# A change to a kernel

A Trainium2 kernel in Tile for eight cores. Each change is traced through the code before it is run; then its result is given, and at the end why.

## The inputs

From the reference program:

~~~python
D_MODEL = 1024
BATCH = 1
SEQ = 2048
DEPTH = 1
D_MIX = D_MODEL
ATTN_HEAD_DIM = 64
ATTN_HEADS = (D_MIX // 2) // ATTN_HEAD_DIM
ATTN_WIDTH = ATTN_HEADS * ATTN_HEAD_DIM
DILATED_PATTERNS = ((128, 1), (512, 4), (2048, 16))
ALIBI_MAX_BIAS = 8.0
HGRN_KEY_DIM = 128
HGRN_VAL_DIM = 128
HGRN_HEADS = (D_MIX - ATTN_WIDTH) // HGRN_VAL_DIM
HGRN_WIDTH = HGRN_HEADS * HGRN_VAL_DIM
HGRN_FDIM = HGRN_HEADS * HGRN_KEY_DIM
HGRN_CHUNK = 64
IN_SPLITS = (ATTN_WIDTH, ATTN_WIDTH, ATTN_WIDTH, HGRN_FDIM, HGRN_FDIM, HGRN_FDIM, HGRN_WIDTH, HGRN_WIDTH)
D_IN = 3 * ATTN_WIDTH + 3 * HGRN_FDIM + 2 * HGRN_WIDTH
N_EXPERTS = 16
CAPACITY_FACTOR = 2
D_FF_EXPERT = D_MODEL
NORM_EPS = 1e-6
NEG_INF = -1e30
kernel_name = "hybrid_dilated_attn_hgrn2_ecmoe"
_drawn_inputs = setup_float32
def setup_float32(seed: int = 0) -> dict:
    key = jax.random.key(0)
    ks = jax.random.split(key, 16)
    f32 = jnp.float32
    nrm = lambda k, shape, fan_in: jax.random.normal(k, shape, f32) * (fan_in ** -0.5)
    gain = lambda k, shape: 1.0 + 0.02 * jax.random.normal(k, shape, f32)
    return {
        "x": jax.random.normal(ks[0], (BATCH, SEQ, D_MODEL), f32),
        "norm1_w": gain(ks[1], (DEPTH, D_MODEL)),
        "w_in": nrm(ks[2], (DEPTH, D_MODEL, D_IN), D_MODEL),
        "attn_q_norm_w": gain(ks[3], (DEPTH, ATTN_HEAD_DIM)),
        "attn_k_norm_w": gain(ks[4], (DEPTH, ATTN_HEAD_DIM)),
        "hgrn_lb_fwd": 1.0 + 0.1 * jax.random.normal(ks[5], (DEPTH + 1, HGRN_FDIM), f32),
        "hgrn_lb_bwd": 1.0 + 0.1 * jax.random.normal(ks[6], (DEPTH + 1, HGRN_FDIM), f32),
        "hgrn_out_norm_w": gain(ks[7], (DEPTH, HGRN_VAL_DIM)),
        "w_out": nrm(ks[8], (DEPTH, D_MIX, D_MODEL), D_MIX),
        "norm2_w": gain(ks[9], (DEPTH, D_MODEL)),
        "w_router": nrm(ks[10], (DEPTH, D_MODEL, N_EXPERTS), D_MODEL),
        "w_expert_gate": nrm(ks[11], (DEPTH, N_EXPERTS, D_MODEL, D_FF_EXPERT), D_MODEL),
        "w_expert_up": nrm(ks[12], (DEPTH, N_EXPERTS, D_MODEL, D_FF_EXPERT), D_MODEL),
        "w_expert_down": nrm(ks[13], (DEPTH, N_EXPERTS, D_FF_EXPERT, D_MODEL), D_FF_EXPERT),
    }
def setup_float32(seed=0):
    import zlib
    import numpy as np
    out = dict(_drawn_inputs(seed))
    spreads = {}
    factors = {'norm1_w': 3.321,
     'attn_q_norm_w': 8.0,
     'attn_k_norm_w': 8.0,
     'hgrn_lb_fwd': 8.0,
     'hgrn_lb_bwd': 8.0,
     'hgrn_out_norm_w': 4.904,
     'norm2_w': 3.984}
    for name, (base, spread) in spreads.items():
        noise = np.random.default_rng([zlib.crc32(name.encode()), seed]).standard_normal(out[name].shape)
        drawn = base * np.exp(spread * noise) if base else spread * noise
        out[name] = jnp.asarray(drawn.astype(out[name].dtype))
    for name, factor in factors.items():
        out[name] = (out[name] * factor).astype(out[name].dtype)
    return out
def setup_inputs():
    return {k: jnp.asarray(v).astype(jnp.bfloat16) for k, v in setup_float32(0).items()}
~~~

## The kernel

This version passes the check below. Parts that the changes do not touch are left out, as marked.

~~~python
import numpy as np
import concourse.bass as bass
import concourse.tile as tile
from concourse import mybir
from concourse.kernels.custom_comms import mesh
F32 = mybir.dt.float32
BF = mybir.dt.bfloat16
HF = mybir.dt.float16
I32 = mybir.dt.int32
U32 = mybir.dt.uint32
AF = mybir.ActivationFunctionType
OP = mybir.AluOpType
# ... lines 13 to 16 left out
S = 2048
NB = 16
KC = 8
# ... lines 20 to 28 left out
def kernel(tc, ins, outs):
    nc = tc.nc
    pid = nc.partition_id()
    par = pid % 2
# ... lines 33 to 35 left out
    with es:
        const = es.enter_context(tc.sbuf_pool(name="const", bufs=1))
        longp = es.enter_context(tc.sbuf_pool(name="longp", bufs=1))
        mid = es.enter_context(contextlib.ExitStack())
        mp = mid.enter_context(tc.sbuf_pool(name="mp", bufs=1))
        pr_ = es.enter_context(contextlib.ExitStack())
        wts = pr_.enter_context(tc.sbuf_pool(name="wts", bufs=1, side="right"))
        psA = es.enter_context(tc.psum_pool(name="psA", bufs=4))
        psS = es.enter_context(tc.psum_pool(name="psS", bufs=2))
        psC = es.enter_context(tc.psum_pool(name="psC", bufs=2))
        def pA(name="pa"):
            return psA.tile([128, 512], F32, name=name, tag="a")
        def pS(name="pss"):
            return psS.tile([128, 512], F32, name=name, tag="s")
        def pC(name="pcc"):
            return psC.tile([128, 512], F32, name=name, tag="c")
        onesb = const.tile([128, 128], BF, name="onesb")
        onesh = const.tile([128, 128], HF, name="onesh")
# ... lines 54 to 56 left out
        nc.gpsimd.affine_select(out=ijh[:, 0, :], in_=onesh[:], pattern=[[-1, 128]], compare_op=OP.is_equal,
                                fill=0.0, base=0, channel_multiplier=1)
        nc.gpsimd.affine_select(out=ijh[:, 1, :], in_=onesh[:], pattern=[[1, 128]], compare_op=OP.is_equal,
                                fill=0.0, base=-127, channel_multiplier=1)
        identh = ijh[:, 0, :]
# ... lines 62 to 65 left out
        epst = const.tile([128, 1], F32, name="epst")
# ... lines 67 to 78 left out
        def load_w(name, off, n, eng):
            t = wts.tile([128, KC, n], BF, name="wr_" + name)
            src = w_in[0].rearrange("(k p) c -> p k c", p=128)
# ... lines 82 to 101 left out
        with nc.allow_non_contiguous_dma(reason="small"):
            nc.gpsimd.dma_start(out=lbr[:, 0, :], in_=ins["hgrn_lb_fwd"][:, bass.ds(head * 128, 128)].rearrange("l p -> p l"))
            nc.gpsimd.dma_start(out=lbr[:, 1, :], in_=ins["hgrn_lb_bwd"][:, bass.ds(head * 128, 128)].rearrange("l p -> p l"))
        n1f = const.tile([128, KC], F32, name="n1f")
        nc.vector.tensor_copy(n1f[:], n1[:])
        act = mp
        hg = mp
        kT = act.tile([128, S], HF, name="kT")
        qT = act.tile([128, S], HF, name="qT")
        vT = act.tile([128, S], HF, name="vT")
        qh = hg.tile([128, S], HF, name="qh")
        qp = hg.tile([128, S], HF, name="qp")
        kh = hg.tile([128, S], HF, name="kh")
# ... lines 115 to 121 stand in the diff
        xo = woutp.tile([128, 2, 1024], BF, name="xo")
        hT = wts.tile([128, KC, S], HF, name="hT")
        rden = act.tile([128, S], BF, name="rden")
        num = act.tile([128, S], F32, name="num")
        qkr, msr = rden[:].bitcast(HF), num
        ss = const.tile([128, NB], F32, name="ss")
        rr = const.tile([128, NB], F32, name="rr")
        hpool = pr_.enter_context(tc.sbuf_pool(name="hpool", bufs=3, side="right"))
        tmp = pr_.enter_context(tc.sbuf_pool(name="tmp", bufs=2, side="right"))
        sqj = longp.tile([128, 1024], BF, name="sqj")
        wex = {}
        def load_expert(pool, e, nm):
            t = pool.tile([128, KC, 1024], BF, name=f"we_{nm}{e}")
            nc.sync.dma_start(out=t[:], in_=ins["w_expert_" + nm][0, e].rearrange("(k p) c -> p k c", p=128))
            wex[nm, e] = t
        wqkh = wts.tile([128, KC, 128], HF, name="wqkh")
        wvh = wts.tile([128, KC, 128], HF, name="wvh")
# ... lines 139 to 141 left out
        def scale_w(dst, src):
            n = src.shape[2]
            nc.vector.tensor_tensor(dst, src, n1[:].rearrange("p (k o) -> p k o", o=1).to_broadcast([128, KC, n]), OP.mult)
        def normalise(xt_, sscol, rcol, dst):
            nc.scalar.activation(sqj[:], xt_[:], AF.Square, accum_out=sscol)
            nc.vector.tensor_scalar(rcol, sscol, 1.0 / 1024, EPS, OP.mult, OP.add)
            nc.gpsimd.tensor_tensor(rcol, rcol, mhalf[:], OP.pow)
            nc.vector.tensor_scalar(dst, xt_[:], rcol, None, OP.mult)
        def transpose_block(h, dst, perm, eng):
            pt = psA.tile([128, KC, 128], HF, name="ptr", tag="a")
            for kc in range(KC):
                nc.tensor.transpose(pt[:, kc, :], h[:, kc * 128:(kc + 1) * 128], perm)
            if eng == 0:
                nc.scalar.activation(dst, pt[:], AF.Copy)
            else:
                nc.vector.tensor_copy(dst, pt[:])
# ... lines 158 to 174 left out
        def gate_consts():
            nc.vector.tensor_copy(lbt[:], lbr[:, bass.ds(par, 1), :].rearrange("p a b -> p (a b)"))
            nc.vector.tensor_tensor(lbd[:], lbt[:, 1:2], lbt[:, 0:1], OP.subtract)
            nc.scalar.activation(oml[:], lbd[:], AF.Tanh, scale=0.5)
            nc.vector.tensor_scalar(oml[:], oml[:], 0.5, 0.5, OP.mult, OP.add)
            nc.vector.tensor_scalar(omlh[:, 0:1], oml[:], -0.5, None, OP.mult)
            nc.vector.tensor_scalar(omlh[:, 1:2], oml[:], 0.5, None, OP.mult)
            nc.vector.tensor_scalar(fb[:], oml[:], -0.5, 1.0, OP.mult, OP.add)
            nc.vector.memset(bones[:], 0.0)
            nc.vector.memset(bones[0:64, 0:64], 1.0 / 64)
            nc.vector.memset(bones[64:128, 64:128], 1.0 / 64)
        bpool = mp
        slt = const.tile([128, 8], F32, name="slt")
        slope = const.tile([128, 1], F32, name="slope")
        dist = bpool.tile([128, 256], F32, name="dist")
        dneg = bpool.tile([128, 256], F32, name="dneg")
# ... lines 191 to 196 stand in the diff
                nc.sync.dma_start(out=wqk[64:128, 0:1], in_=ins["attn_k_norm_w"][0].rearrange("(p o) -> p o", o=1))
# ... lines 198 to 203 stand in the diff
                    nc.gpsimd.memset(v_[:, u * 512:(u + 1) * 512], 0.0)
            for t_ in (kT, vT):
                v_ = t_[64:65, :].bitcast(F32)
# ... lines 207 to 212 stand in the diff
            for l in range(7):
                B = 1 << l
                nb = 64 // B
                m = mask[:, 128 + 64 * l: 192 + 64 * l].rearrange("p (b t) -> p b t", t=B)
                nc.gpsimd.affine_select(out=m, in_=m, pattern=[[-2 * B, nb], [0, B]], compare_op=OP.is_ge,
                                        fill=0.0, base=0, channel_multiplier=1)
# ... lines 219 to 224 stand in the diff
            nc.gpsimd.iota(dist[:], pattern=[[1, 256]], base=-64, channel_multiplier=-1, allow_small_or_imprecise_dtypes=True)
            nc.vector.tensor_scalar(dneg[:], dist[:], -1.0, None, OP.mult)
            nc.vector.tensor_tensor(dneg[:], dneg[:], dist[:], OP.min)
            nc.gpsimd.affine_select(out=dneg[:], in_=dneg[:], pattern=[[1, 256]], compare_op=OP.is_ge,
                                    fill=-1e30, base=0, channel_multiplier=-1)
            nc.gpsimd.affine_select(out=dneg[:], in_=dneg[:], pattern=[[-1, 256]], compare_op=OP.is_ge,
                                    fill=-1e30, base=128, channel_multiplier=1)
            for d in (1, 4, 16):
                b = bpool.tile([128, 256], BF, name=f"bias{d}")
                nc.vector.tensor_scalar(b[:], dneg[:], slope[:], float(d), OP.mult, OP.mult)
                bias[d] = b
            nc.vector.tensor_scalar(wqkf[0:64], wqk[0:64, 0:1], 0.125, None, OP.mult)
            nc.vector.tensor_copy(wqkf[64:128], wqk[64:128, 0:1])
        sso = longp.tile([128, 2], F32, name="sso")
# ... lines 239 to 244 stand in the diff
                gate_consts()
            if j == 2:
                scale_w(wfh, wraw["f"][:])
            if j == 3:
                scale_w(whq, wraw["hq"][:])
                scale_w(whi, wraw["hi"][:])
        for c in range(4):
            cs = slice(c * 512, (c + 1) * 512)
            nxt = list(range(4 * c + 4, min(NB, 4 * c + 8)))
            p = proj(wfh, c)
            th = tmp.tile([128, 512], F32, name="th", tag="th")
            nc.scalar.activation(th[:], p[:], AF.Tanh, scale=0.5)
            if nxt:
                block(nxt[0])
            nc.vector.tensor_scalar(kh[:, cs], th[:], omlh[:, 0:1], omlh[:, 1:2], OP.mult, OP.add)
            nc.vector.tensor_scalar(fl[0][:, cs], th[:], omlh[:, 1:2], fb[:], OP.mult, OP.add)
            p = proj(whq, c)
            nc.scalar.activation(qh[:, cs], p[:], AF.Silu)
            if nxt:
                block(nxt[1])
            if c == 0:
                scale_w(wqkh[:, :, 0:64], wraw["q"][:])
                scale_w(wqkh[:, :, 64:128], wraw["k"][:])
                scale_w(wvh[:, :, 0:64], wraw["v"][:])
                scale_w(wvh[:, :, 64:128], wraw["v"][:])
            nc.vector.tensor_tensor(qp[:, cs], qh[:, cs], fl[0][:, cs], OP.mult)
            pv = pA("pv")
            for jj in range(4):
                j = 4 * c + jj
                for kc in range(KC):
                    nc.tensor.matmul(pv[:, jj * 128:(jj + 1) * 128], hT[:, kc, j * 128:(j + 1) * 128], whi[:, kc, :],
                                     start=(kc == 0), stop=(kc == KC - 1))
            nc.scalar.activation(vh[:, 4 * c:4 * c + 4, :].rearrange("p a b -> p (a b)"), pv[:], AF.Copy)
# ... lines 278 to 290 stand in the diff
            nc.vector.tensor_copy(qkr[:, cs], p[:])
# ... lines 292 to 329 stand in the diff
        _dbg(tc, "kh0", kh[:])
        _dbg(tc, "f7", fl[7][:])
        pr_.close()
# ... lines 333 to 433 stand in the diff
                    pt = psS.tile([128, 8, 128], HF, name="pvt", tag="s")
                    for i in range(8):
                        ti = g * 8 + i
                        r, n = ti // npr, ti % npr
                        nc.tensor.transpose(pt[:, i, :], vv[:, r, n * 128:(n + 1) * 128], identh)
                    nc.scalar.activation(vd[d][:, g * 8:(g + 1) * 8, :], pt[:, :, 0:66], AF.Copy)
                    yield
            tiles = {}
            for d in (1, 4, 16):
                L = S // d
                npr = L // 128
                tl = []
                for r in range(d):
                    for n in range(npr):
                        lo, hi = max(0, 128 * n - 64), min(L, 128 * n + 192)
                        tl.append((r, n, lo, hi, lo - (128 * n - 64)))
                tiles[d] = tl
            mx = {}
            for d in (16, 4, 1):
# ... lines 453 to 457 left out
                while i < NB:
# ... lines 459 to 461 left out
                    while len(grp) < per and i + len(grp) < NB:
# ... lines 463 to 467 left out
                        grp.append(o)
# ... lines 469 to 472 left out
                    bb = bias[d][:, c0:c0 + w].rearrange("p (o b) -> p o b", o=1).to_broadcast([128, n, w])
                    nc.tensor.matmul(pv, identb[:], bb, start=True, stop=False, skip_group_check=True)
                    for gi, ti in enumerate(grp):
                        r, nn, lo, hi, _ = tl[ti]
                        nc.tensor.matmul(pv[:, gi, :], sub(qT, d, r, nn * 128, nn * 128 + 128), sub(kT, d, r, lo, hi),
                                         start=False, stop=True, skip_group_check=True)
                    if n == 1:
                        o = mx[d][:, grp[0]:grp[0] + 1]
                    else:
                        st = grp[1] - grp[0]
                        o = mx[d][:, grp[0]:grp[-1] + 1:st]
# ... lines 484 to 501 stand in the diff
            e4 = mpool.tile([128, 4], BF, name="e4")
            e4f = mpool.tile([128, 4], F32, name="e4f")
            nc.vector.tensor_reduce(e4f[:], identb[:].rearrange("p (b r) -> p r b", r=4), AX.X, OP.add)
            nc.vector.tensor_copy(e4[:], e4f[:])
            r1 = mpool.tile([128, 16, 16], BF, name="r1")
            nc.vector.tensor_tensor(r1[:], mx[1][:].rearrange("p (j o) -> p j o", o=1).to_broadcast([128, 16, 16]),
                                    e1[:].rearrange("p (o r) -> p o r", o=1).to_broadcast([128, 16, 16]), OP.mult)
            r4 = mpool.tile([128, 4, 4, 4], BF, name="r4")
            m4v = mx[4][:].rearrange("p (r n) -> p n r", n=4)
            for n in range(4):
                nc.vector.tensor_tensor(r4[:, n], m4v[:, n:n + 1, :].to_broadcast([128, 4, 4]),
                                        e4[:].rearrange("p (a o) -> p a o", o=1).to_broadcast([128, 4, 4]), OP.mult)
            pj = pS("pj")
            for j in range(16):
                nc.tensor.matmul(pj[:, 0:16], bs1[:, 128 - 8 * j:256 - 8 * j], r1[:, j, :], start=(j == 0), stop=(j == 15))
            pj4 = pC("pj4")
            for n in range(4):
                nc.tensor.matmul(pj4[:, 0:16], bs4[:, 128 - 32 * n:256 - 32 * n], r4[:, n].rearrange("p a b -> p (a b)"),
# ... lines 520 to 528 stand in the diff
                for i in range(4):
                    nc.tensor.matmul(pr[:, i * 128:(i + 1) * 128], mz[:, g * 4 + i, :], identb[:], start=True, stop=True)
                nc.scalar.activation(qT[64:65, :].rearrange("p (i r) -> p r i", r=16)[:, g * 4:(g + 1) * 4, :],
                                     pr[64:65, :].rearrange("p (r i) -> p r i", r=4), AF.Copy, scale=-1.0)
            _dbg(tc, "qT2", qT[:])
            yield
            first = True
            for d in (16, 4, 1):
                tl = tiles[d]
                npr = NB // d
                acc = {}
                started = {}
                def flush(ci, d=d):
                    nonlocal first
                    p = acc.pop(ci)
                    if d == 16:
                        dst = num[0:65, :].rearrange("p (l r) -> p r l", r=16)[:, 4 * ci:4 * ci + 4, :]
                        src = p[0:65, :].rearrange("p (r l) -> p r l", r=4)
                    elif d == 4:
                        dst = num[0:65, :].rearrange("p (l r) -> p r l", r=4)[:, ci, :]
                        src = p[0:65, :]
                    else:
                        dst = num[0:65, ci * 512:(ci + 1) * 512]
                        src = p[0:65, :]
                    if d == 16:
# ... lines 554 to 559 stand in the diff
                    grp = list(range(i, i + per))
                    i += per
                    ps = pS("psB_")
                    offs = []
                    off = 0
                    for ti in grp:
                        offs.append(off)
                        off += tl[ti][3] - tl[ti][2]
                    first_mm = True
                    for gi, ti in enumerate(grp):
                        r, nn, lo, hi, c0 = tl[ti]
                        w = hi - lo
                        nc.tensor.matmul(ps[:, offs[gi]:offs[gi] + w], identb[:], bias[d][:, c0:c0 + w], start=first_mm, stop=False,
                                         skip_group_check=True)
                        first_mm = False
                    for gi, ti in enumerate(grp):
                        r, nn, lo, hi, c0 = tl[ti]
                        w = hi - lo
                        nc.tensor.matmul(ps[:, offs[gi]:offs[gi] + w], sub(kT, d, r, nn * 128, nn * 128 + 128), sub(qT, d, r, lo, hi),
# ... lines 579 to 581 left out
                    for gi, ti in enumerate(grp):
# ... lines 583 to 585 left out
                        while a < hi:
                            g0 = r * L + a
                            ci = g0 // 512
# ... lines 589 to 595 left out
                            nc.tensor.matmul(acc[ci][0:65, cc0:cc0 + b - a], vd[d][:, ti, 0:65],
                                             pt[:, offs[gi] + a - lo:offs[gi] + b - lo], start=st, stop=True, skip_group_check=True)
                            a = b
                        for ci in sorted(acc):
                            end = (ci + 1) * 512
                            if d == 1:
                                last = min(NB - 1, 4 * ci + 4)
                            else:
                                last = 4 * ci + 3
                            if ti >= last:
                                flush(ci)
                    yield
        def merge(a, b, na, nb):
            pend = [a, b]
            while pend:
                for g_, n_ in ((a, na), (b, nb)):
# ... lines 612 to 644 stand in the diff
        mxp = mxs.enter_context(tc.sbuf_pool(name="mxp", bufs=1, reuse_waits="tile"))
        mixT = mxp.tile([128, 8, 256], HF, name="mixT")
        gA = ghA[:].rearrange("p (h two) t -> p h two t", two=2)
        oS = mxp.tile([128, 4, 256], F32, name="oS")
        nc.vector.tensor_tensor(oS[:], gA[:, :, 0, :], gA[:, :, 1, ::-1], OP.add)
        sqo = mxp.tile([128, 4, 256], BF, name="sqo")
        nc.scalar.activation(sqo[:], oS[:], AF.Square)
        ones128 = tl_.tile([128, 128], BF, name="ones128")
        nc.gpsimd.memset(ones128[:], 1.0 / 128)
        wonf = tl_.tile([128, 1], F32, name="wonf")
        nc.vector.tensor_copy(wonf[:], won[:])
        ro = mxp.tile([128, 4, 256], F32, name="ro")
        for u in range(2):
            p = pA("pmo")
            nc.tensor.matmul(p[:], ones128[:], sqo[:, 2 * u:2 * u + 2, :].rearrange("p a b -> p (a b)"), start=True, stop=True)
            rv = ro[:, 2 * u:2 * u + 2, :].rearrange("p a b -> p (a b)")
            nc.scalar.activation(rv, p[:], AF.Ln, bias=epst[:])
            nc.scalar.activation(rv, rv, AF.Exp, scale=-0.5)
        nc.vector.scalar_tensor_tensor(oS[:], oS[:], wonf[:], ro[:], OP.mult, OP.mult)
# ... lines 664 to 687 left out
        pl = pA("pl")
# ... lines 689 to 749 left out
        nc.gpsimd.affine_select(out=ut[:], in_=onesb[:], pattern=[[1, 128]], compare_op=OP.is_gt, fill=0.0, base=0,
                                channel_multiplier=-1)
        zer = tl_.tile([128, 16], F32, name="zer")
        nc.vector.memset(zer[:], 0.0)
        def prefix(src, nm):
# ... lines 755 to 762 left out
            pos = tl_.tile([128, 2, 16], F32, name="pos" + nm)
# ... lines 764 to 766 left out
        posb, _ = prefix(sel[:, 1].rearrange("p e j -> p (e j)"), "b")
        _, inca = prefix(sel[:, 0].rearrange("p e j -> p (e j)"), "a")
# ... lines 769 to 775 left out
        pos, _ = prefix(keep[:].rearrange("p e j -> p (e j)"), "k")
# ... lines 777 to 789 left out
        ohp = es.enter_context(tc.sbuf_pool(name="ohp", bufs=4, reuse_waits="tile"))
        idx = tl_.tile([128, 2, 2], U32, name="idx")
        idxs = tl_.tile([128, 2, 2], U32, name="idxs")
        gate = tl_.tile([128, 2, 2], F32, name="gate")
# ... lines 794 to 811 left out
        gp = es.enter_context(tc.sbuf_pool(name="gp", bufs=2, reuse_waits="tile"))
# ... lines 813 to 834 left out
        def down(e, dh):
# ... lines 836 to 839 left out
                    nc.tensor.matmul(p[:], hid[e][:, f, hf * 128:(hf + 1) * 128], wex["down", e][:, f, dh * 512:(dh + 1) * 512],
                                     start=(f == 0), stop=(f == 7))
# ... lines 842 to 871 left out
        xpl = es.enter_context(tc.sbuf_pool(name="xpl", bufs=3, side="right", reuse_waits="tile"))
# ... lines 873 to 879 left out
~~~

## The check

Each version is built for the chip and then run in the instruction-level simulator with its race detector on. The run must end, and the outputs must be finite and agree with the reference within bounds. A version can fail by a data race, a semaphore race, a deadlock, NaN or inf, wrong values, a read of memory that it has not written, or a refusal by the build. The simulator fills memory that was never written with NaN and refuses most reads of bytes that still belong to an earlier tile. Tile gives a tile its slot at its first write; tiles of one tag take their slots in the order in which the code first writes them, while other ready work may be reordered; a deadlock over slots is found when the kernel is built.

## Change 1, to the kernel above

~~~diff
--- before.py
+++ after.py
@@ -115,7 +115,6 @@
         fl = [hg.tile([128, S >> l], F32, name=f"f{l}") for l in range(8)]
         vh = hg.tile([128, NB, 128], HF, name="vh")
         woutp = longp
-        wout = woutp.tile([128, 8, 1024], BF, name="wout")
         wgt = wts.tile([128, KC, 512], BF, name="wgt")
         wrt = woutp.tile([128, KC, 16], BF, name="wrt")
         n2b = woutp.tile([128, 1024], BF, name="n2b")
@@ -191,6 +190,9 @@
         bias = {}
         mask = bpool.tile([128, 576], HF, name="mask")
         wqkf = const.tile([128, 1], F32, name="wqkf")
+        def after_x(*aps):
+            for ap in aps:
+                nc.gpsimd.tensor_copy(ap, rr[0:1, NB - 1:NB])
         def consts_a():
             with nc.allow_non_contiguous_dma(reason="small"):
                 nc.sync.dma_start(out=wqk[0:64, 0:1], in_=ins["attn_q_norm_w"][0].rearrange("(p o) -> p o", o=1))
@@ -198,6 +200,9 @@
                 nc.sync.dma_start(out=won[:], in_=ins["hgrn_out_norm_w"][0].rearrange("(p o) -> p o", o=1))
             nc.gpsimd.affine_select(out=identb[:], in_=onesb[:], pattern=[[-1, 128]], compare_op=OP.is_equal,
                                     fill=0.0, base=0, channel_multiplier=1)
+            for t_ in (kT, qT, vT):
+                v_ = t_[64:65, :].bitcast(F32)
+                after_x(v_[:, 0:1], v_[:, 512:513])
             for t_ in (kT, qT, vT):
                 v_ = t_[64:128, :].bitcast(F32)
                 for u in range(2):
@@ -207,6 +212,7 @@
                 for u in range(2):
                     nc.gpsimd.memset(v_[:, u * 512:(u + 1) * 512], ONE_PAIR)
         def consts_b():
+            after_x(mask[0:1, 0:1])
             nc.gpsimd.memset(mask[:], 1.0)
             nc.gpsimd.affine_select(out=mask[:, 0:128], in_=mask[:, 0:128], pattern=[[-1, 128]], compare_op=OP.is_equal,
                                     fill=0.0, base=0, channel_multiplier=1)
@@ -219,6 +225,7 @@
                 nc.gpsimd.affine_select(out=m, in_=m, pattern=[[2 * B, nb], [0, B]], compare_op=OP.is_ge,
                                         fill=0.0, base=B - 1, channel_multiplier=-1)
         def consts_c():
+            after_x(slt[0:1, 0:1], dist[0:1, 0:1])
             for i in range(8):
                 nc.gpsimd.memset(slt[:, i:i + 1], 2.0 ** (-(i + 1)))
             nc.vector.tensor_copy(slope[:], slt[:, bass.ds(pid, 1)])
@@ -239,6 +246,132 @@
         rro = longp.tile([128, 2], F32, name="rro")
         hTo = wts.tile([128, KC, 256], HF, name="hTo")
         wgh = wgt[:].bitcast(HF)
+        at5 = [hg.tile([128, 8, 64], HF, name=f"at5{h}") for h in range(2)]
+        at6 = [hg.tile([128, 8, 64], HF, name=f"at6{h}") for h in range(2)]
+        bs1 = mp.tile([128, 256], BF, name="bs1")
+        bs4 = mp.tile([128, 256], BF, name="bs4")
+        mz = mp.tile([128, 16, 128], BF, name="mz")
+        def consts_d():
+            for t_ in at5 + at6:
+                v_ = t_[:].rearrange("p a b -> p (a b)").bitcast(F32)
+                after_x(v_[0:1, 0:1])
+                nc.gpsimd.memset(v_, 0.0)
+            for u in range(2):
+                v_ = mz[:].rearrange("p a b -> p (a b)").bitcast(F32)[:, u * 512:(u + 1) * 512]
+                after_x(v_[0:1, 0:1])
+                nc.gpsimd.memset(v_, 0.0)
+            after_x(bs1[0:1, 0:1], bs4[0:1, 0:1])
+            nc.gpsimd.memset(bs1[:], 1.0)
+            nc.gpsimd.affine_select(out=bs1[:], in_=bs1[:], pattern=[[-16, 256]], compare_op=OP.is_ge, fill=0.0,
+                                    base=16 * 128, channel_multiplier=1)
+            nc.gpsimd.affine_select(out=bs1[:], in_=bs1[:], pattern=[[16, 256]], compare_op=OP.is_ge, fill=0.0,
+                                    base=15 - 16 * 128, channel_multiplier=-1)
+            nc.gpsimd.memset(bs4[:], 1.0)
+            nc.gpsimd.affine_select(out=bs4[:], in_=bs4[:], pattern=[[-4, 256]], compare_op=OP.is_ge, fill=0.0,
+                                    base=4 * 128, channel_multiplier=1)
+            nc.gpsimd.affine_select(out=bs4[:], in_=bs4[:], pattern=[[4, 256]], compare_op=OP.is_ge, fill=0.0,
+                                    base=3 - 4 * 128, channel_multiplier=-1)
+        sbA = longp.tile([128, 8, 256], BF, name="sbA")
+        spool = mid.enter_context(tc.sbuf_pool(name="spool", bufs=8))
+        atp = mid.enter_context(tc.sbuf_pool(name="atp", bufs=2))
+        vd = {}
+        mpool = mp
+        state = {}
+        def hgrn(h, pH):
+            if h == 0:
+                state["f"] = spool.tile([128, 128], F32, name="stf", tag="stf", bufs=3)
+                nc.vector.memset(state["f"][:], 0.0)
+                state["h"] = spool.tile([128, 128], BF, name="sth", tag="sth")
+                nc.vector.memset(state["h"][:], 0.0)
+            if True:
+                hs = slice(h * 1024, (h + 1) * 1024)
+                atd = atp.tile([128, 8, 128], HF, name="atd", tag="atd")
+                atl = []
+                for g in range(2):
+                    pd = pH("pd")
+                    for i in range(4):
+                        c = h * 8 + g * 4 + i
+                        ts_ = slice(c * 128, (c + 1) * 128)
+                        nc.tensor.matmul(pd[:, i * 128:(i + 1) * 128], kh[:, ts_], qh[:, ts_], start=True, stop=True)
+                    nc.vector.tensor_tensor(atd[:, g * 4:(g + 1) * 4, :], pd[:].rearrange("p (c t) -> p c t", t=128),
+                                            mask[:, 0:128].rearrange("p (o t) -> p o t", o=1).to_broadcast([128, 4, 128]), OP.mult)
+                    yield
+                for l in range(7):
+                    B = 1 << l
+                    pl = pH("plev")
+                    for i in range(8):
+                        ts_ = slice((h * 8 + i) * 128, (h * 8 + i + 1) * 128)
+                        qv = qp[:, ts_].rearrange("p (b two t) -> p b two t", two=2, t=B)[:, :, 1, :]
+                        nc.tensor.matmul(pl[:, i * 64:(i + 1) * 64].rearrange("p (b t) -> p b t", t=B), kh[:, ts_], qv,
+                                         start=True, stop=True)
+                    qv = qp[:, hs].rearrange("p (b two t) -> p b two t", two=2, t=B)[:, :, 1, :]
+                    kv = kh[:, hs].rearrange("p (b two t) -> p b two t", two=2, t=B)[:, :, 0, :]
+                    nblk = 1024 // (2 * B)
+                    w = 1024 >> l
+                    fv = fl[l][:, h * w:(h + 1) * w].rearrange("p (b two) -> p b two", two=2)
+                    nc.vector.tensor_tensor(qv, qv, fv[:, :, 0:1].to_broadcast([128, nblk, B]), OP.mult)
+                    nc.gpsimd.tensor_tensor(kv, kv, fv[:, :, 1:2].to_broadcast([128, nblk, B]), OP.mult)
+                    plv = pl[:].rearrange("p (c t) -> p c t", t=64)
+                    if l < 5:
+                        at = atp.tile([128, 8, 64], HF, name="at", tag=f"at{l}")
+                        nc.vector.tensor_tensor(at[:], plv, mask[:, 128 + 64 * l:192 + 64 * l].rearrange("p (o t) -> p o t", o=1)
+                                                .to_broadcast([128, 8, 64]), OP.mult)
+                    elif l == 5:
+                        at = at5[h]
+                        nc.scalar.activation(at[0:32, :, 0:32], plv[0:32, :, 0:32], AF.Copy)
+                        nc.scalar.activation(at[64:96, :, 32:64], plv[64:96, :, 32:64], AF.Copy)
+                    else:
+                        at = at6[h]
+                        nc.scalar.activation(at[0:64], plv[0:64], AF.Copy)
+                    atl.append(at)
+                    yield
+                pkt = pH("pkt")[:].bitcast(HF).rearrange("p (c t) -> p c t", t=128)
+                for i in range(8):
+                    nc.tensor.transpose(pkt[:, i, :], kh[:, (h * 8 + i) * 128:(h * 8 + i + 1) * 128], identh)
+                ktk = atp.tile([128, 8, 128], HF, name="ktk", tag="ktk", bufs=1)
+                nc.scalar.activation(ktk[:], pkt, AF.Copy)
+                yield
+                for g in range(2):
+                    pu = pH("pu")
+                    for i in range(4):
+                        c = h * 8 + g * 4 + i
+                        nc.tensor.matmul(pu[:, i * 128:(i + 1) * 128], ktk[:, g * 4 + i, :], vh[:, c, :], start=True, stop=True)
+                    yield
+                    po = pH("po")
+                    for i in range(4):
+                        c = h * 8 + g * 4 + i
+                        ts_ = slice(c * 128, (c + 1) * 128)
+                        oc = po[:, i * 128:(i + 1) * 128]
+                        nc.tensor.matmul(oc, vh[:, c, :], atd[:, g * 4 + i, :], start=(i == 0), stop=False, skip_group_check=True)
+                        for l in range(7):
+                            B = 1 << l
+                            o = oc.rearrange("p (b two t) -> p b two t", two=2, t=B)[:, :, 1, :]
+                            nc.tensor.matmul(o, vh[:, c, :], atl[l][:, g * 4 + i, :].rearrange("p (b t) -> p b t", t=B),
+                                             start=False, stop=False, skip_group_check=True)
+                        nc.tensor.matmul(oc, state["h"][:], qp[:, ts_], start=False, stop=True, skip_group_check=True)
+                        if c < NB - 1:
+                            prv = state["f"]
+                            stf = state["f"] = spool.tile([128, 128], F32, name="stf", tag="stf", bufs=3)
+                            nc.vector.scalar_tensor_tensor(stf[:], prv[:], fl[7][:, c:c + 1], pu[:, i * 128:(i + 1) * 128],
+                                                           OP.mult, OP.add)
+                            sth = state["h"] = spool.tile([128, 128], BF, name="sth", tag="sth")
+                            nc.scalar.activation(sth[:], stf[:], AF.Copy)
+                        yield
+                    for u in range(2):
+                        j = h * 4 + g * 2 + u
+                        pos = par * (7 - 2 * j) + j
+                        nc.scalar.activation(sbA[:, bass.ds(pos, 1), :].rearrange("p a b -> p (a b)"), po[:, u * 256:(u + 1) * 256], AF.Copy)
+                    yield
+        def take(g_, n_):
+            for _ in range(n_):
+                next(g_, None)
+        h0 = hgrn(0, pC)
+        sg = longp.tile([128, 4, 256], HF, name="sg")
+        def qk_norm(cs):
+            nc.scalar.activation(msr[:, cs], msr[:, cs], AF.Ln, bias=epst[:])
+            nc.scalar.activation(msr[:, cs], msr[:, cs], AF.Exp, scale=-0.5)
+            nc.vector.scalar_tensor_tensor(kT[0:64, cs], qkr[64:128, cs], wqkf[64:128], msr[64:128, cs], OP.mult, OP.mult)
+            nc.vector.scalar_tensor_tensor(qT[0:64, cs], qkr[0:64, cs], wqkf[0:64], msr[0:64, cs], OP.mult, OP.mult)
         for j in range(4):
             block(j)
             if j == 1:
@@ -278,13 +411,33 @@
             if nxt:
                 block(nxt[2])
             if c == 2:
-                for t_ in (xo[0:1, 0, 0:1], wgt[0:1, 0, 0:1], wout[0:1, 0, 0:1], wrt[0:1, 0, 0:1], n2b[0:1, 0:1]):
+                for t_ in (xo[0:1, 0, 0:1], wgt[0:1, 0, 0:1], wrt[0:1, 0, 0:1], n2b[0:1, 0:1]):
                     nc.gpsimd.tensor_copy(t_, xts[NB - 1][0:1, 0:1])
                 nc.sync.dma_start(out=xo[:], in_=x[0, bass.ds(pid * 256, 256), :].rearrange("(t p) d -> p t d", p=128))
                 nc.sync.dma_start(out=wgt[:], in_=w_in[0].rearrange("(k p) c -> p k c", p=128)[:, :, 3584:4096])
-                nc.sync.dma_start(out=wout[:], in_=ins["w_out"][0].rearrange("(k p) c -> p k c", p=128))
                 nc.sync.dma_start(out=wrt[:], in_=ins["w_router"][0].rearrange("(k p) c -> p k c", p=128))
                 nc.sync.dma_start(out=n2b[:], in_=ins["norm2_w"][0:1, :].to_broadcast([128, 1024]))
+            for l in range(7):
+                w = 512 >> l
+                src = fl[l][:, c * w:(c + 1) * w].rearrange("p (b two) -> p b two", two=2)
+                nc.vector.tensor_tensor(fl[l + 1][:, c * (w // 2):(c + 1) * (w // 2)], src[:, :, 0], src[:, :, 1], OP.mult)
+            if c == 3:
+                for t in range(2):
+                    h = hpool.tile([128, 1024], HF, name="h", tag="h")
+                    normalise(xo[:, t, :], sso[:, t:t + 1], rro[:, t:t + 1], h[:])
+                    transpose_block(h, hTo[:, :, t * 128:(t + 1) * 128], identh, 1)
+                scale_w(wgh, wgt[:])
+                take(h0, 6)
+                for g2 in range(2):
+                    p = pA("pg")
+                    for u in range(2):
+                        hh = g2 * 2 + u
+                        for kc in range(KC):
+                            nc.tensor.matmul(p[:, u * 256:(u + 1) * 256], wgh[:, kc, hh * 128:(hh + 1) * 128], hTo[:, kc, :],
+                                             start=(kc == 0), stop=(kc == KC - 1))
+                    nc.scalar.activation(sg[:, 2 * g2:2 * g2 + 2, :].rearrange("p a b -> p (a b)"), p[:], AF.Silu)
+                nc.scalar.preload_act_table_set("natural_log_exp_and_others")
+                qk_norm(slice(0, 1536))
             p = proj(wqkh, c)
             sq = tmp.tile([128, 512], BF, name="sq", tag="sq")
             nc.scalar.activation(sq[:], p[:], AF.Square)
@@ -292,38 +445,20 @@
             if nxt:
                 block(nxt[3])
             p = proj(wvh, c)
-            nc.scalar.activation(vT[0:64, cs], p[0:64, :], AF.Copy)
             pm = pS("pms")
             nc.tensor.matmul(pm[:], bones[:], sq[:], start=True, stop=True)
             nc.scalar.activation(msr[:, cs], pm[:], AF.Copy)
-            for l in range(7):
-                w = 512 >> l
-                src = fl[l][:, c * w:(c + 1) * w].rearrange("p (b two) -> p b two", two=2)
-                nc.vector.tensor_tensor(fl[l + 1][:, c * (w // 2):(c + 1) * (w // 2)], src[:, :, 0], src[:, :, 1], OP.mult)
+            if c == 3:
+                qk_norm(cs)
+            nc.scalar.activation(vT[0:64, cs], p[0:64, :], AF.Copy)
             if c == 0:
                 consts_a()
             if c == 1:
                 consts_b()
-            if c == 3:
+                consts_d()
+            if c == 2:
                 consts_c()
-                for t in range(2):
-                    h = hpool.tile([128, 1024], HF, name="h", tag="h")
-                    normalise(xo[:, t, :], sso[:, t:t + 1], rro[:, t:t + 1], h[:])
-                    transpose_block(h, hTo[:, :, t * 128:(t + 1) * 128], identh, 1)
-                scale_w(wgh, wgt[:])
-        sg = longp.tile([128, 4, 256], HF, name="sg")
-        for g2 in range(2):
-            p = pA("pg")
-            for u in range(2):
-                hh = g2 * 2 + u
-                for kc in range(KC):
-                    nc.tensor.matmul(p[:, u * 256:(u + 1) * 256], wgh[:, kc, hh * 128:(hh + 1) * 128], hTo[:, kc, :],
-                                     start=(kc == 0), stop=(kc == KC - 1))
-            nc.scalar.activation(sg[:, 2 * g2:2 * g2 + 2, :].rearrange("p a b -> p (a b)"), p[:], AF.Silu)
-        nc.scalar.activation(msr[:], msr[:], AF.Ln, bias=epst[:])
-        nc.scalar.activation(msr[:], msr[:], AF.Exp, scale=-0.5)
-        nc.vector.scalar_tensor_tensor(qT[0:64, :], qkr[0:64, :], wqkf[0:64], msr[0:64, :], OP.mult, OP.mult)
-        nc.vector.scalar_tensor_tensor(kT[0:64, :], qkr[64:128, :], wqkf[64:128], msr[64:128, :], OP.mult, OP.mult)
+                take(h0, 6)
         _dbg(tc, "qT", qT[:])
         _dbg(tc, "kT", kT[:])
         _dbg(tc, "vh", vh[:])
@@ -333,101 +468,20 @@
         wpool1 = es.enter_context(tc.sbuf_pool(name="wpool1", bufs=1, side="right", reuse_waits="tile"))
         w0s = es.enter_context(contextlib.ExitStack())
         wpool0 = w0s.enter_context(tc.sbuf_pool(name="wpool0", bufs=1, side="right", reuse_waits="tile"))
-        for pl_, e_, nm_ in ((wpool0, 0, "gate"), (wpool0, 0, "up"), (wpool0, 0, "down"), (wpool1, 1, "gate")):
-            load_expert(pl_, e_, nm_)
-        sbA = longp.tile([128, 8, 256], BF, name="sbA")
-        spool = mid.enter_context(tc.sbuf_pool(name="spool", bufs=8))
-        atp = mid.enter_context(tc.sbuf_pool(name="atp", bufs=2))
-        ptp = mid.enter_context(tc.sbuf_pool(name="ptp", bufs=3))
-        stf = hg.tile([128, 128], F32, name="stf")
-        vd = {}
-        mpool = mp
-        def hgrn():
-            nc.vector.memset(stf[:], 0.0)
-            sth = spool.tile([128, 128], BF, name="sth", tag="sth")
-            nc.vector.memset(sth[:], 0.0)
-            for h in range(2):
-                hs = slice(h * 1024, (h + 1) * 1024)
-                atd = atp.tile([128, 8, 128], HF, name="atd", tag="atd")
-                atl = []
-                for g in range(2):
-                    pd = pA("pd")
-                    for i in range(4):
-                        c = h * 8 + g * 4 + i
-                        ts_ = slice(c * 128, (c + 1) * 128)
-                        nc.tensor.matmul(pd[:, i * 128:(i + 1) * 128], kh[:, ts_], qh[:, ts_], start=True, stop=True)
-                    nc.vector.tensor_tensor(atd[:, g * 4:(g + 1) * 4, :], pd[:].rearrange("p (c t) -> p c t", t=128),
-                                            mask[:, 0:128].rearrange("p (o t) -> p o t", o=1).to_broadcast([128, 4, 128]), OP.mult)
-                    yield
-                for l in range(7):
-                    B = 1 << l
-                    pl = pA("plev")
-                    for i in range(8):
-                        ts_ = slice((h * 8 + i) * 128, (h * 8 + i + 1) * 128)
-                        qv = qp[:, ts_].rearrange("p (b two t) -> p b two t", two=2, t=B)[:, :, 1, :]
-                        nc.tensor.matmul(pl[:, i * 64:(i + 1) * 64].rearrange("p (b t) -> p b t", t=B), kh[:, ts_], qv,
-                                         start=True, stop=True)
-                    qv = qp[:, hs].rearrange("p (b two t) -> p b two t", two=2, t=B)[:, :, 1, :]
-                    kv = kh[:, hs].rearrange("p (b two t) -> p b two t", two=2, t=B)[:, :, 0, :]
-                    nblk = 1024 // (2 * B)
-                    w = 1024 >> l
-                    fv = fl[l][:, h * w:(h + 1) * w].rearrange("p (b two) -> p b two", two=2)
-                    nc.vector.tensor_tensor(qv, qv, fv[:, :, 0:1].to_broadcast([128, nblk, B]), OP.mult)
-                    nc.gpsimd.tensor_tensor(kv, kv, fv[:, :, 1:2].to_broadcast([128, nblk, B]), OP.mult)
-                    plv = pl[:].rearrange("p (c t) -> p c t", t=64)
-                    if l < 5:
-                        at = atp.tile([128, 8, 64], HF, name="at", tag=f"at{l}")
-                        nc.vector.tensor_tensor(at[:], plv, mask[:, 128 + 64 * l:192 + 64 * l].rearrange("p (o t) -> p o t", o=1)
-                                                .to_broadcast([128, 8, 64]), OP.mult)
-                    elif l == 5:
-                        at = at5[h]
-                        nc.scalar.activation(at[0:32, :, 0:32], plv[0:32, :, 0:32], AF.Copy)
-                        nc.scalar.activation(at[64:96, :, 32:64], plv[64:96, :, 32:64], AF.Copy)
-                    else:
-                        at = at6[h]
-                        nc.scalar.activation(at[0:64], plv[0:64], AF.Copy)
-                    atl.append(at)
-                    yield
-                pkt = psA.tile([128, 8, 128], HF, name="pkt", tag="a")
-                for i in range(8):
-                    nc.tensor.transpose(pkt[:, i, :], kh[:, (h * 8 + i) * 128:(h * 8 + i + 1) * 128], identh)
-                ktk = atp.tile([128, 8, 128], HF, name="ktk", tag="ktk", bufs=1)
-                nc.scalar.activation(ktk[:], pkt[:], AF.Copy)
-                yield
-                for g in range(2):
-                    pu = pA("pu")
-                    for i in range(4):
-                        c = h * 8 + g * 4 + i
-                        nc.tensor.matmul(pu[:, i * 128:(i + 1) * 128], ktk[:, g * 4 + i, :], vh[:, c, :], start=True, stop=True)
-                    yield
-                    po = pA("po")
-                    for i in range(4):
-                        c = h * 8 + g * 4 + i
-                        ts_ = slice(c * 128, (c + 1) * 128)
-                        oc = po[:, i * 128:(i + 1) * 128]
-                        nc.tensor.matmul(oc, vh[:, c, :], atd[:, g * 4 + i, :], start=(i == 0), stop=False, skip_group_check=True)
-                        for l in range(7):
-                            B = 1 << l
-                            o = oc.rearrange("p (b two t) -> p b two t", two=2, t=B)[:, :, 1, :]
-                            nc.tensor.matmul(o, vh[:, c, :], atl[l][:, g * 4 + i, :].rearrange("p (b t) -> p b t", t=B),
-                                             start=False, stop=False, skip_group_check=True)
-                        nc.tensor.matmul(oc, sth[:], qp[:, ts_], start=False, stop=True, skip_group_check=True)
-                        if c < NB - 1:
-                            nc.vector.scalar_tensor_tensor(stf[:], stf[:], fl[7][:, c:c + 1], pu[:, i * 128:(i + 1) * 128],
-                                                           OP.mult, OP.add)
-                            sth = spool.tile([128, 128], BF, name="sth", tag="sth")
-                            nc.scalar.activation(sth[:], stf[:], AF.Copy)
-                        yield
-                    for u in range(2):
-                        j = h * 4 + g * 2 + u
-                        pos = par * (7 - 2 * j) + j
-                        nc.scalar.activation(sbA[:, bass.ds(pos, 1), :].rearrange("p a b -> p (a b)"), po[:, u * 256:(u + 1) * 256], AF.Copy)
-                    yield
+        ptp = mid.enter_context(tc.sbuf_pool(name="ptp", bufs=3, reuse_waits="tile"))
+        wout = wpool1.tile([128, 8, 1024], BF, name="wout")
+        nc.sync.dma_start(out=wout[:], in_=ins["w_out"][0].rearrange("(k p) c -> p k c", p=128))
+        for nm_ in ("gate", "up", "down"):
+            load_expert(wpool0, 0, nm_)
+        sbB = longp.tile([64, 8, 256], BF, name="sbB")
+        rdh = rden[:].bitcast(HF)
+        for u in range(4):
+            nc.gpsimd.memset(rden[:].bitcast(F32)[:, u * 256:(u + 1) * 256], 0.0)
         def sub(t, d, r, a, b):
             return t[:].rearrange("p (l r) -> p r l", r=d)[:, r, a:b]
         def attn():
             for d in (1, 4, 16):
-                vd[d] = mp.tile([128, NB, 66], HF, name=f"v{d}")
+                vd[d] = ptp.tile([128, NB, 66], HF, name=f"v{d}", bufs=1)
                 vv = vT[:].rearrange("p (l r) -> p r l", r=d)
                 npr = NB // d
                 for g in range(2):
@@ -484,18 +538,6 @@
                     nc.vector.tensor_reduce(o, pv, AX.X, OP.max)
                     yield
             e1 = mpool.tile([128, 16], BF, name="e1")
-            bs1 = mpool.tile([128, 256], BF, name="bs1")
-            nc.gpsimd.memset(bs1[:], 1.0)
-            nc.gpsimd.affine_select(out=bs1[:], in_=bs1[:], pattern=[[-16, 256]], compare_op=OP.is_ge, fill=0.0,
-                                    base=16 * 128, channel_multiplier=1)
-            nc.gpsimd.affine_select(out=bs1[:], in_=bs1[:], pattern=[[16, 256]], compare_op=OP.is_ge, fill=0.0,
-                                    base=15 - 16 * 128, channel_multiplier=-1)
-            bs4 = mpool.tile([128, 256], BF, name="bs4")
-            nc.gpsimd.memset(bs4[:], 1.0)
-            nc.gpsimd.affine_select(out=bs4[:], in_=bs4[:], pattern=[[-4, 256]], compare_op=OP.is_ge, fill=0.0,
-                                    base=4 * 128, channel_multiplier=1)
-            nc.gpsimd.affine_select(out=bs4[:], in_=bs4[:], pattern=[[4, 256]], compare_op=OP.is_ge, fill=0.0,
-                                    base=3 - 4 * 128, channel_multiplier=-1)
             e1f = mpool.tile([128, 16], F32, name="e1f")
             nc.vector.tensor_reduce(e1f[:], identb[:].rearrange("p (b r) -> p r b", r=16), AX.X, OP.add)
             nc.vector.tensor_copy(e1[:], e1f[:])
@@ -520,9 +562,6 @@
                                  start=(n == 0), stop=(n == 3))
             mj = mpool.tile([128, 16], F32, name="mj")
             nc.vector.tensor_tensor(mj[:], pj[:, 0:16], mx[16][:], OP.max)
-            mz = mpool.tile([128, 16, 128], BF, name="mz")
-            for u in range(2):
-                nc.gpsimd.memset(mz[:].rearrange("p a b -> p (a b)").bitcast(F32)[:, u * 512:(u + 1) * 512], 0.0)
             nc.vector.tensor_tensor(mz[:, :, 64], pj4[:, 0:16], mj[:], OP.max)
             for g in range(4):
                 pr = pS("pr")
@@ -554,6 +593,17 @@
                         nc.scalar.activation(dst, src, AF.Copy)
                     else:
                         nc.vector.tensor_tensor(dst, dst, src, OP.add)
+                if d == 1:
+                    cs = slice(ci * 512, (ci + 1) * 512)
+                    nc.scalar.activation(num[64:65, cs], num[64:65, cs], AF.Ln)
+                    nc.scalar.activation(rdh[64:65, cs], num[64:65, cs], AF.Exp, scale=-1.0)
+                    pr = pA("pden")
+                    nc.tensor.matmul(pr[:], onesh[:], rdh[:, cs], start=True, stop=True)
+                    for u in range(2):
+                        j = 2 * ci + u
+                        pos = par * (7 - 2 * j) + j
+                        nc.vector.tensor_tensor(sbB[:, bass.ds(pos, 1), :].rearrange("p a b -> p (a b)"),
+                                                num[0:64, j * 256:(j + 1) * 256], pr[0:64, u * 256:(u + 1) * 256], OP.mult)
                 per = 4 if d == 16 else 2
                 i = 0
                 while i < NB:
@@ -612,33 +662,23 @@
                     for _ in range(n_):
                         if g_ in pend and next(g_, "end") == "end":
                             pend.remove(g_)
-        at5 = [hg.tile([128, 8, 64], HF, name=f"at5{h}") for h in range(2)]
-        at6 = [hg.tile([128, 8, 64], HF, name=f"at6{h}") for h in range(2)]
-        for t_ in at5 + at6:
-            nc.gpsimd.memset(t_[:].rearrange("p a b -> p (a b)").bitcast(F32), 0.0)
-        merge(hgrn(), attn(), 1, 1)
+        h1 = hgrn(1, pA)
+        at_ = attn()
+        def seq():
+            yield from h0
+            yield from h1
+        merge(seq(), at_, 1, 2)
         _dbg(tc, "qT2", qT[:])
         _dbg(tc, "sbA", sbA[:])
         ghA = longp.tile([128, 8, 256], BF, name="ghA")
         mesh.tile_mesh_alltoall_device(tc, ghA[:], sbA[:], replica_groups=ALL)
-        nc.scalar.activation(num[64:65, :], num[64:65, :], AF.Ln)
-        nc.gpsimd.memset(rden[:], 0.0)
-        nc.scalar.activation(rden[64:65, :], num[64:65, :], AF.Exp, scale=-1.0)
-        sbB = longp.tile([64, 8, 256], BF, name="sbB")
-        for c in range(4):
-            pr = pA("pden")
-            nc.tensor.matmul(pr[:], onesb[:], rden[:, c * 512:(c + 1) * 512], start=True, stop=True)
-            for u in range(2):
-                j = 2 * c + u
-                pos = par * (7 - 2 * j) + j
-                nc.vector.tensor_tensor(sbB[:, bass.ds(pos, 1), :].rearrange("p a b -> p (a b)"),
-                                        num[0:64, j * 256:(j + 1) * 256], pr[0:64, u * 256:(u + 1) * 256], OP.mult)
         _dbg(tc, "sbB", sbB[:])
         ghB = longp.tile([64, 8, 256], BF, name="ghB")
         mesh.tile_mesh_alltoall_device(tc, ghB[:], sbB[:], replica_groups=ALL)
         mid.close()
         tl_ = es.enter_context(tc.sbuf_pool(name="tl", bufs=1, reuse_waits="tile"))
         tmp = es.enter_context(tc.sbuf_pool(name="tmp2", bufs=2, reuse_waits="tile"))
+        load_expert(tl_, 1, "gate")
         load_expert(tl_, 1, "up")
         load_expert(tl_, 1, "down")
         mxs = es.enter_context(contextlib.ExitStack())
~~~

### Trace

1. The diff, hunk by hunk.
 - `wout` leaves `woutp`.
 - `after_x` is new: a GpSimd copy from `rr[0:1, NB - 1:NB]`. `consts_a`, `consts_b` and `consts_c` call it on `kT`, `qT`, `vT`, `mask`, `slt`, `dist`.
 - `consts_d`, `at5`, `at6`, `bs1`, `bs4`, `mz`, `sbA`, `spool`, `atp`, `hgrn(h, pH)`, `take`, `sg`, `qk_norm` move up or are new.
 - In the `c` loop the `fl` products move before `proj(wqkh, c)`, six steps of `h0` are taken twice at `c == 3`, and `qk_norm` runs in two parts. `consts_d` runs at `c == 1`, `consts_c` at `c == 2`.
 - After `pr_.close()`, `wout` goes to `wpool1` and `ptp` holds `v{d}`; `rden` is cleared.
 - `flush` divides by the denominator for `d == 1`; `merge` runs `seq()` against `at_`.
 - Expert 1's gate weights go to `tl_`.

2. First trips of the `h0` generator. `take(h0, 6)` yields after `pd` for g=0 and g=1 and after levels 0 to 3. It reads `kh`, `qh`, `qp` at columns 0:1024, written at c=0 and c=1, and `mask`, written at c=1. Is `fl[l]` ready for h=0? Level l reads `fl[l][:, 0:1024 >> l]`; trips c=0 and c=1 each write `512 >> l` of those columns. All bytes have a writer before the read.

3. The second `take(h0, 6)` covers levels 4, 5 and 6, then `pkt`, `pu` and `po`. `at5[0]` and `at6[0]` are cleared by `consts_d` at c=1, and their ScalarE copies write the used sub-blocks later. `vh[:, 0:8, :]` comes from c=0 and c=1. `state["h"]` is cleared at the first step. These reads close.

4. PSUM slots of tag "c" (two). Can `pu` and `po` block each other? In one g, `pu` is held until the last `scalar_tensor_tensor` and `po` until its copies to `sbA`. That is two of two, and the next `pu` takes the slot of a tile whose readers precede it. The remaining four steps of `h0` finish in `merge` while `at_` is still at its `vd` transposes on tag "s", before `pj4` takes tag "c". No cycle appears.

5. `stf` now rotates over three slots of tag "stf". Each update reads `prv` and writes a new tile, so two are live at once, and 2 < 3. `h1` continues from `state`, since `seq()` runs `h0` to its end first. This closes by the generator order.

6. `qk_norm(slice(0, 1536))` at c=3. `msr` and `qkr` for columns 0:1536 are written at c=0, 1 and 2. `wqkf` comes from `consts_c` at c=2, and `wqk` from `consts_a` at c=0. The last quarter runs after its own `msr` copy. Each tensor and pointer-scalar input of one instruction starts at the same partition, 64 or 0, so the quadrant rule has nothing to catch.

7. `rdh` and the `d == 1` flush. `rden` is cleared as four F32 pieces of 256, which is 1024 words or 2048 halves: the whole row. `qkr` has the same bytes, and its last readers are the `qk_norm` calls before. Only row 64 of `rdh` then gets 1/den, so `onesh.T @ rdh` broadcasts row 64. Does `num` at `cs` have all three patterns? The `d == 1` add precedes the new block only if the block belongs after it; the printed hunk's place is between `flush`'s add and `per = 4`, at the indentation of the flush body. The add comes first. fp16 1/den is in range where den is at least about 1, which the max subtraction gives.

8. Moved weights. `wex["gate", 1]` is now loaded into `tl_`, after `mid.close()`, with the key unchanged. `wout` in `wpool1` keeps its name and 16 KiB, and replaces the 16 KiB gate tile there. The space total with `atp` and `spool` live beside `wts` cannot be formed from the printed lines.

9. `after_x` reads `rr[0:1, 15:16]`. Who writes column 15 before each call? The printed writer is `normalise(xt_, sscol, rcol, dst)`: VectorE writes `rcol`, then GpSimd applies the power. The body of `block` lies in left-out lines; the tile `rr` of `NB` columns and the per-tile `rcol` suggest that `block(j)` writes column j.

10. Trips of `block`. Before the loop, j=0 to 3. At c=0, `nxt` = [4, 5, 6, 7]; at c=1, [8, 9, 10, 11]; at c=2, [12, 13, 14, 15]; at c=3, empty. So `block(15)` is first called at c=2 as `nxt[3]`.

11. Calls of `after_x`. `consts_a` runs at the end of c=0, when blocks 0 to 7 have been written. `consts_b` and `consts_d` run at the end of c=1, after blocks 0 to 11. `consts_c` runs at the end of c=2, after block 15. Thus the calls in `consts_a`, `consts_b` and `consts_d` read column 15 ahead of its writer in program order.

12. Could an order of execution rescue it? The dependency is taken from program order: a read coded before the write gets no wait on that write; the write instead must come after the read. So the copy at c=0 cannot see the value of block 15. No printed line sets `rr` as a whole. The older hold in the c=2 code copies from `xts[NB - 1]`, a loaded tile, not from `rr`.

13. Does the copied value reach an output? In `consts_a` the copies go to words 0 and 512 of row 64 of `kT`, `qT`, `vT`, and memsets of `[64:128]` cover them. `mask[0:1, 0:1]` and the `at5`, `mz`, `bs1`, `bs4` words are likewise overwritten. A NaN would therefore vanish before any arithmetic. The fault is the read itself: column 15 of `rr` holds unwritten bytes, which the check counts as a failure.

14. Weighing. The nested generator, the PSUM slots and the denominator path close. The space sum stays open. The earliest fault met is the read of `rr[0:1, 15:16]` by `after_x` in `consts_a` at c=0; it holds on every schedule, since its only printed kind of writer is coded two trips later. What remains uncertain is the unseen body of `block`: a version that fills all of `rr` early would close it. The forecast is a read of memory never written.

Verdict before the run: it reads memory that it has not written, or goes out of bounds (chance of passing: 36 in 100).

### Result

The version read memory that it had not written, or went out of bounds.

~~~text
concourse.bass_interp.WorkerFailure: Worker process crashed during simulation: 1 (exit code 1), 2 (exit code 1), 3 (exit code 1), 4 (exit code 1), 6 (exit code 1), 7 (exit code 1), 8 (exit code 1)
Worker 1 raised RuntimeError: Attempt to read data for sbuf tensor rr_195 (id: 53) accessed memory that's uninitialized
(The other workers' errors are in this exception's `raised`, and on stderr.)
~~~

## Trying a fix

Steps 9 to 14 found this: the message's `rr_195` is `rr`, whose column 15 `after_x` reads at c=0 and c=1. The hold needs a written column. Likely `block(j)` writes column j, so `4 * c + 7` names the newest: 7, 11, then 15.

~~~diff
--- before.py
+++ after.py
@@ -193,5 +193,5 @@
         def after_x(*aps):
             for ap in aps:
-                nc.gpsimd.tensor_copy(ap, rr[0:1, NB - 1:NB])
+                nc.gpsimd.tensor_copy(ap, rr[0:1, 4 * c + 7:4 * c + 8])
         def consts_a():
             with nc.allow_non_contiguous_dma(reason="small"):
~~~

All `after_x` calls come after `block(4 * c + 7)` of their own trip, so each copy likely reads a written column and waits for it. No tile or byte is added. The column rests on the left-out body of `block`. The first fault hid everything later in the run, so also whether the `d == 1` division fills all of `sbB` after its adds. That keeps the chance moderate. Chance of passing: 66 in 100.

The patched version produced NaN or inf.

~~~text
concourse.bass_interp.WorkerFailure: Worker process crashed during simulation: 1 (exit code 1), 2 (exit code 1), 3 (exit code 1), 4 (exit code 1), 5 (exit code 1), 6 (exit code 1), 7 (exit code 1), 8 (exit code 1)
Worker 1 raised bass_rust.NonfiniteError: dt.float32@num_193_set+132608:[[2048, 1], [1, 512]]_acted has 280 nonfinite elements, 54.6875%
(The other workers' errors are in this exception's `raised`, and on stderr.)
~~~

### A second try, on top of the first

The first fault is gone: no read of `rr` is reported, and another fault that it hid now shows. The message names `num` at 132608, which is 64 * 2048 + 1536: row 64, columns 1536:2048, so ci = 3. Its activation leaves 280 of 512 elements nonfinite. `if d == 1:` is indented as `def flush`, outside its body, which step 7 took otherwise. It therefore runs once, when the last pass starts, with `ci = g0 // 512` left at 3 by `d == 4`. `num` then lacks the `d == 1` terms, while its maximum covers all three patterns; partial sums can underflow to 0, whose `Ln` is infinite. Chunks 0 to 2 of `sbB` would stay unwritten. The block has to run in `flush`, after the add, for each `ci`.

~~~diff
--- before.py
+++ after.py
@@ -594,15 +594,15 @@
                     else:
                         nc.vector.tensor_tensor(dst, dst, src, OP.add)
-                if d == 1:
-                    cs = slice(ci * 512, (ci + 1) * 512)
-                    nc.scalar.activation(num[64:65, cs], num[64:65, cs], AF.Ln)
-                    nc.scalar.activation(rdh[64:65, cs], num[64:65, cs], AF.Exp, scale=-1.0)
-                    pr = pA("pden")
-                    nc.tensor.matmul(pr[:], onesh[:], rdh[:, cs], start=True, stop=True)
-                    for u in range(2):
-                        j = 2 * ci + u
-                        pos = par * (7 - 2 * j) + j
-                        nc.vector.tensor_tensor(sbB[:, bass.ds(pos, 1), :].rearrange("p a b -> p (a b)"),
-                                                num[0:64, j * 256:(j + 1) * 256], pr[0:64, u * 256:(u + 1) * 256], OP.mult)
+                    if d == 1:
+                        cs = slice(ci * 512, (ci + 1) * 512)
+                        nc.scalar.activation(num[64:65, cs], num[64:65, cs], AF.Ln)
+                        nc.scalar.activation(rdh[64:65, cs], num[64:65, cs], AF.Exp, scale=-1.0)
+                        pr = pA("pden")
+                        nc.tensor.matmul(pr[:], onesh[:], rdh[:, cs], start=True, stop=True)
+                        for u in range(2):
+                            j = 2 * ci + u
+                            pos = par * (7 - 2 * j) + j
+                            nc.vector.tensor_tensor(sbB[:, bass.ds(pos, 1), :].rearrange("p a b -> p (a b)"),
+                                                    num[0:64, j * 256:(j + 1) * 256], pr[0:64, u * 256:(u + 1) * 256], OP.mult)
                 per = 4 if d == 16 else 2
                 i = 0
~~~

Each of the four `d == 1` flushes now adds its last terms, then inverts its own row 64 and writes two pieces of `sbB`: eight pieces in all. The other two patterns have flushed by then. The risk added is three more `pden` tiles of tag "a", shared with `h1`; the popped accumulator's reader is coded first, so its slot can free. The build already passed the space total, and values after the exchange are still unseen. Chance of passing: 85 in 100.

The patched version passed the check.

The run confirms that both faults are gone; the patched version was not run on a chip. The second patch cures the indentation fault, but no run tested it alone. `4 * c + 7` rests on a guess that `block(j)` writes column j, whose body is left out; the runs show only that columns 7, 11 and 15 were written before they were read. It gives up part of the hold: `consts_a` waits for block 7 and `consts_b` and `consts_d` for block 11, not for the last. The underflow in the second cause remains an inference. The second try's "`ci = g0 // 512` left at 3" has the right value, but the name is last bound by `for ci in sorted(acc)`, in the flush check of `d == 4`'s last tile.

## Why change 1 failed

The check fails most reads of never-written memory, this copy's among them, and Tile takes a dependency from program order, so such a read must be coded after its writer. Before change 1 these setup calls read no `rr`. The second rule is Python's: a line level with `def` is outside the function. Before the change the division stood after `merge`, in its own loop over all four chunks.

On a chip the read of `rr` does no harm, by the code: later memsets or an iota overwrite every copied word (not run); only the intended ordering would be lost. The misplaced `if d == 1:` block is a separate fault, and would harm a chip.

The trace in hindsight. The forecast was right. Steps 9 to 12 decided it; the block count holds. The result settles step 14's doubt: nothing fills `rr` early. Steps 9 and 11 rested on the left-out body of `block`; step 10 counts printed calls.

Step 1 is false: "twice at `c == 3`"; one `take(h0, 6)` is at c=2, one at c=3. Its "`flush` divides by the denominator for `d == 1`" is false as well, for the reason given under step 7.

Step 4 is false in "remaining four steps": `hgrn` yields 22 times (2 for `pd`, 7 levels, 1 for `pkt`, 6 for each of two g), so after two takes of six, ten remain. `merge` gives `at_` two steps a round, so its six `vd` yields are used up in the third round and `h0` is not finished "while `at_` is still at its `vd` transposes". The patched version keeps this code, so no deadlock follows from it.

Step 7 is false: "at the indentation of the flush body". `if d == 1:` stands level with `def flush`. Its "The add comes first" is false as well: the block runs before every add of the `d == 1` pass. Step 14's "the denominator path close" falls with it. The trace missed this second fault; the run of the first try showed it, and the patched version removes it.

To carry over. When a helper reads a late result only to create ordering, count at each call site whether that result's writer is already coded. When a block is inserted after a nested function, read its indentation to see whether it runs per call or once with a leftover loop variable.
